# A change to a kernel

A Trainium2 kernel in raw Bass. Each change is traced through the code before it is run; then its result is given, and at the end why.

## The inputs

From the reference program:

~~~python
D_MODEL = 1024
BATCH = 1
SEQ = 512
DEPTH = 2
HEAD_DIM = 64
N_A_LAYERS = DEPTH // 2
N_B_LAYERS = DEPTH - N_A_LAYERS
MAIN_W = (3 * D_MODEL) // 4
DIFF_HEADS = MAIN_W // (2 * HEAD_DIM)
DIFF_W = DIFF_HEADS * 2 * HEAD_DIM
SB_HEADS = MAIN_W // HEAD_DIM
SB_W = SB_HEADS * HEAD_DIM
MEM_HEADS = 4
MEM_LEN = 256
MEM_W = D_MODEL - MAIN_W
MEM_HEAD_DIM = MEM_W // MEM_HEADS
MIX_W = DIFF_W + MEM_W
A_IN = 3 * DIFF_W + MEM_W + MIX_W
B_IN = SB_W + MEM_W + MIX_W
ROPE_DIM = HEAD_DIM // 4
ROPE_THETA = 500000.0
BLOCK = 128
EPS = 1e-6
CHUNK = 64
GM_WIDTH = 1024
GM_GROUPS = 4
GM_BLOCK = 128
MLA_HEADS = 8
MLA_NOPE = 128
MLA_ROPE = 64
MLA_VDIM = 128
MLA_QK_DIM = MLA_NOPE + MLA_ROPE
MLA_Q_RANK = 384
MLA_KV_RANK = 256
MLA_WIDTH = MLA_HEADS * MLA_VDIM
ROPE_THETA_2 = 10000.0
Q_BLOCK = 128
LRU_WIDTH = 1280
LRU_BLOCKS = 16
LRU_BW = LRU_WIDTH // LRU_BLOCKS
LRU_C = 8.0
CONV_W = 4
N_IN = sum(IN_SIZES)
_drawn_inputs = setup_inputs
def setup_inputs(seed=0):
    out = dict(first_inputs(seed))
    for name, value in second_inputs(seed + 1).items():
        if name != "x":
            out[name + "_2"] = value
    return out
def setup_inputs(seed=0):
    import zlib
    import numpy as np
    out = dict(_drawn_inputs(seed))
    spreads = {}
    factors = {'a_q_norm': 4.754,
     'a_k_norm': 4.111,
     'a_lambda_q1': 3.3,
     'a_lambda_k2': 8.0,
     'a_subln': 3.773,
     'kv_norm': 5.679,
     'b_norm': 5.498,
     'mem_norm': 8.0,
     'mem_q_norm': 8.0,
     'mem_k_norm': 8.0,
     'gm_ln_g_2': 40.288,
     'gm_ln_b_2': 42.424,
     'gm_bs_2': 36.8,
     'mla_q_norm_g_2': 23.371,
     'mla_kv_norm_g_2': 22.996,
     'lru_b_a_2': 64.0,
     'lru_b_x_2': 64.0,
     'post_norm_g_2': 23.032,
     'lru_conv_w_2': 4.9,
     'lru_conv_b_2': 8.0,
     'lru_w_a_2': 8.0,
     'lru_w_x_2': 8.0,
     'lru_lambda_2': 8.0,
     'w_proj_c_2': 4.444}
    for name, (base, spread) in spreads.items():
        noise = np.random.default_rng([zlib.crc32(name.encode()), seed]).standard_normal(out[name].shape)
        drawn = base * np.exp(spread * noise) if base else spread * noise
        out[name] = __import__('jax').numpy.asarray(drawn.astype(out[name].dtype))
    for name, factor in factors.items():
        out[name] = (out[name] * factor).astype(out[name].dtype)
    return out
~~~

## The kernel

This version passes the check below. Parts that the changes do not touch are left out, as marked.

~~~python
import math
import numpy as np
import concourse.bass as bass
from concourse import mybir
FP32 = mybir.dt.float32
FP32R = mybir.dt.float32r
INT32 = mybir.dt.int32
BF16 = mybir.dt.bfloat16
ACT = mybir.ActivationFunctionType
ALU = mybir.AluOpType
AX_X = mybir.AxisListType.X
P = 128
SEQ, DM = 512, 1024
KT = DM // P
TB = SEQ // P
HD = 64
# ... lines 17 to 21 left out
MH = 4
LAYERS = 2
LH = 8
QR, KVR = 3, 2
LW = 1280
LT = LW // P
LB = 80
# ... lines 29 to 39 stand in the diff
    out = []
    for l in range(2):
        out += names(f"mem{l}.k", 2) + names(f"mem{l}.v", 2)
    for s in ("a", "b"):
        if s == "a":
            out += names("a.q", MT) + names("a.k", MT) + names("a.v", 6)
        else:
# ... lines 47 to 49 left out
def branch_out(s, blocks):
    out, at = [], 0
    for d in range(KT):
        out.append(f"{s}.merge{d}")
        while at * 8 < blocks * (d + 1):
            out.append(f"{s}.proj{at}")
            at += 1
    return out
def layer_stream():
    out = names("cq", QR) + names("ckv", KVR) + ["kr"] + names("zb", LH) + names("uv", 2) + names("up", 7)
    out += branch_out("b", 8)
    out += names("gv", 8)
# ... lines 62 to 68 stand in the diff
SLOTS = NF + LAYERS * NL
def columns(parts):
    at, out = 0, {}
    for name, n in parts:
        out[name] = at
        at += n
    return out, at
FIRST_COLS, N_FIRST = columns([("a_norm", 8), ("kv_norm", 8), ("b_norm", 8), ("mem_norm", 16), ("a_q", 1),
                               ("a_k", 1), ("subln", 1), ("mem_q", 2), ("mem_k", 2), ("lam", 4)])
LAYER_COLS, N_LAYER = columns([("pre", 8), ("cq", QR), ("ckv", KVR), ("post", 8), ("conv", 4 * LT),
                               ("conv_b", LT), ("b_a", LT), ("b_x", LT), ("lam", LT)])
# ... lines 80 to 83 left out
class Signals:
# ... lines 85 to 88 left out
    def sem(self, kind):
        if kind not in self.sems:
            self.sems[kind] = self.nc.alloc_semaphore(f"{self.section}_{kind}")
            self.counts[kind] = 0
        return self.sems[kind]
    def mark(self, kind, *keys):
        sem = self.sem(kind)
        self.counts[kind] += 1
        for key in keys:
            self.plan[key, self.section] = (kind, self.counts[kind])
        return sem, 1
    def after(self, *key):
        if not self.rehearsed:
            return self.sem("rehearsal"), 1
        kind, count = self.rehearsed[key, self.section]
        return self.sem(kind), count
class Part:
    COUNTED = frozenset("job read sq sq_used sums sums_used std ln_var half_var_used std_used raw raw_used nrm nrm_used "
                        "turned turned_used gate gate_used score score_used max exp beta rest_of prob ptp pt unit mix "
# ... lines 108 to 112 left out
    def mark(self, kind, *keys):
        return self.signals.mark(kind, *[self.named(k) for k in keys])
    def after(self, *key):
        return self.signals.after(*self.named(key))
def build(nc, stream, x_in, mem_in, pos_in, const_in, tables_in, first_in, layer_in, rows_in, ws_in, out, plans):
    base = -(-nc.sbuf_base // 64) * 64
    cursor = [0]
    def place(name, at, shape, dt=FP32):
        size = int(np.prod(shape[1:]))
        assert base + 4 * (at + size) <= nc.sbuf_usable_end, name
        return nc.alloc_sbuf_tensor_at(name, shape, dt, offset=base + 4 * at)
    def sb(name, shape, dt=FP32):
        at = cursor[0]
        cursor[0] += -(-int(np.prod(shape[1:])) // 8) * 8
        return place(name, at, shape, dt)
# ... lines 128 to 135 left out
    lcols = sb("lcol", [P, LAYERS, N_LAYER])
    at_sq = cursor[0]
    sq = sb("sq", [P, 2, SEQ])
# ... lines 139 to 141 left out
    tmp = sb("tmp", [P, SEQ])
# ... lines 143 to 145 left out
    lam8 = sb("lam8", [P, 2, LT])
# ... lines 147 to 152 left out
    y = sb("y", [P, LT, 2, SEQ], FP32R)
    at_0 = cursor[0]
    at_1 = at_y + 2 * MT * SEQ + TB * MAIN
    km, vm = place("km", at_1, [P, 2, 2, MEM]), place("vm", at_1 + 1024, [P, 2, 2, MEM])
    qm, yf1 = place("qm", at_1 + 2048, [P, 2, SEQ]), place("yf1", at_1 + 3072, [P, KT, SEQ])
    memraw = place("memraw", at_1 + 7168, [P, KT, MEM])
    PT = 1664
    prob1, pt1 = place("prob1", at_raw, [P, 8, SEQ]), place("pt1", at_1 + 7168, [P, 2 * PT + 2 * P])
    pt3 = place("pt3", at_sq, [P, PT])
    q1, k1 = place("q1", at_y, [P, MT, SEQ]), place("k1", at_y + 3072, [P, MT, SEQ])
    v1 = place("v1", at_y + 6144, [P, TB, MAIN])
    yf2, kept = place("yf2", at_0, [P, KT, SEQ]), place("kept", at_0 + 4096, [P, SEQ])
    qr = place("qr", at_0 + 4608, [P, 4, SEQ])
    craw, prob2 = place("craw", at_0 + 6656, [P, QR + KVR, SEQ]), place("prob2", at_0 + 6656, [P, 4, SEQ])
    qn, kn = place("qn", at_h, [P, LH, SEQ]), place("kn", at_h + 4096, [P, LH, SEQ])
    pt2 = place("pt2", at_y, [P, 3 * PT])
    kr, v2 = place("kr", at_y + 5120, [P, SEQ]), place("v2", at_y + 5632, [P, TB, DM])
    merged = place("merged", at_0, [P, KT, SEQ])
    gv = place("gv", at_0 + 4608, [P, TB, DM])
    ws, bs = place("ws", at_0 + 8704, [P, 4, P]), place("bs", at_0 + 9216, [P, 4 * P])
# ... lines 173 to 178 stand in the diff
        return nc.alloc_psum_tensor(name, [P, SEQ], FP32)
    proj = [bank("proj0"), bank("proj1")]
    stat, turned = bank("stat"), bank("turned")
    score = [bank("score0"), bank("score1")]
    ptp, mix = bank("ptp"), bank("mix")
    apart = (score + proj, [ptp, turned])
    beside = (score + [turned, proj[1]], [ptp, ptp])
# ... lines 186 to 191 left out
    def lc(l, name, i=0):
        return lcols[:, l, LAYER_COLS[name] + i:LAYER_COLS[name] + i + 1]
# ... lines 194 to 199 left out
    layers_done = nc.alloc_semaphore("layers_done")
    cols_loaded = nc.alloc_semaphore("cols_loaded")
    rows_loaded = nc.alloc_semaphore("rows_loaded")
    stored = nc.alloc_semaphore("stored")
    signals = Signals(nc, "run", plans)
    first = Part(signals, "first")
    layers = [Part(signals, l) for l in range(LAYERS)]
# ... lines 207 to 212 stand in the diff
    def steps_of(kind):
        return [(t, e, i) for t, hs in enumerate(tiles_of(kind)) for i in range(TB) for e in range(len(hs))]
    def unit_of(kind, t, e):
        return t * len(tiles_of(kind)[0]) + e
    def lead(kind):
        return 3
    def run(kind, ahead, now, after):
        steps = steps_of(kind)
        for z in range(-max(d for _, d in ahead), len(steps) + max(d for _, d in after)):
# ... lines 222 to 240 left out
    def pt_cols(kind, u, kb, a, b):
        at = (SEQ if kind == "mem" else SEQ - P) * kb
        return pt_home(kind, u)[:, at + a:at + b]
    def pt_blocks(kind, u, i, nk):
        wide = SEQ if kind == "mem" else SEQ - P
        if nk == 1:
            return pt_home(kind, u)[:, i * P:i * P + P].unsqueeze(1)
        return pt_home(kind, u)[:, 0:nk * wide].rearrange("p (k q) -> p k q", k=nk)[:, :, i * P:i * P + P] \
            if i * P + P <= wide else pt_last(kind, u, nk, wide)
    def pt_last(kind, u, nk, wide):
        at = SEQ - wide
        return pt_home(kind, u)[:, at:at + nk * wide].rearrange("p (k q) -> p k q", k=nk)[:, :, wide - P:wide]
    def mix_of(kind, e):
        return stat if kind == "mla" and e else mix
# ... lines 255 to 262 left out
    class Counts:
        def __init__(self):
            self.n = dict.fromkeys(("job", "sq", "norm", "turn", "head", "step", "map", "unit", "tile", "gate"), 0)
        def next(self, what):
            self.n[what] += 1
            return self.n[what] - 1
    def sp_program(sp):
# ... lines 270 to 274 left out
        sp.dma_start(tmp[:, :].bitcast(INT32), pos_in[0:1, :].partition_broadcast(P)).then_inc(consts_loaded, 16)
# ... lines 276 to 284 left out
    def pool_program(pool):
        for p in range(SLOTS):
            pool.wait_ge(split_upper, p + 1)
            for a in range(0, SLOT, SLOT // 4):
                b = a + SLOT // 4
                ins = nc.gpsimd.tensor_tensor(lower[:, p % RING, a:b], raw_ring[:, p % RAWS, a:b],
                                              upper[:, p % RING, a:b].bitcast(FP32), ALU.subtract)
            ins.then_inc(split_lower, 1)
    def pe_program(pe):
        class Stream:
# ... lines 295 to 298 left out
            def slot(self, name):
                r = self.at[name] % RING
                return lambda a, b: (upper[:, r, a:b], lower[:, r, a:b])
            def need(self, name):
                p = self.at[name]
                if p not in self.seen:
                    assert p - self.gone < RING, name
                    self.seen.add(p)
                    pe.wait_ge(split_lower, p + 1)
            def finish(self, name):
                self.finish_at(self.at[name] + 1)
            def finish_at(self, p):
                self.done = p
        last_at = {}
        def hold(S, j, b):
            at = j % 2 if b < 2 else b
            if at in last_at:
                pe.wait_ge(*S.after("read", last_at[at]))
            last_at[at] = j
        def mm(o, lhsT, rhs, start, stop):
            return nc.tensor.matmul(o, lhsT, rhs, start=start, stop=stop)
        def products(o, lhsT, rhs, start, stop):
            first_ = nc.tensor.matmul(o, lhsT[0], rhs[0], start=start, stop=False)
            nc.tensor.matmul(o, lhsT[0], rhs[1], start=False, stop=False)
            return first_, nc.tensor.matmul(o, lhsT[1], rhs[0], start=False, stop=stop)
        def both(src, tile, a, b):
            return src[:, tile, 0, a:b], src[:, tile, 1, a:b]
        def release(W, ins):
            if W.done > W.gone:
                ins.then_inc(slots_used, W.done - W.gone)
                W.gone = W.done
        def job_units(S, C, W, pairs, cols=SEQ, at=None):
            j = C.next("job")
            at = j % 2 if at is None else at
            if at in last_at:
                pe.wait_ge(*S.after("read", last_at[at]))
            last_at[at] = j
            for n, (name, lhsT, rhs, key) in enumerate(pairs):
# ... lines 337 to 339 left out
                begun, ins = products(proj[at][:, 0:cols], lhsT, rhs, n == 0, n == len(pairs) - 1)
# ... lines 341 to 345 left out
            ins.then_inc(*S.mark("projected", ("job", j)))
        def job(S, C, W, pairs, cols=SEQ):
            for _ in job_units(S, C, W, pairs, cols):
                pass
# ... lines 350 to 355 left out
        def full(S, C, W, name, src, key, cols=SEQ, release_=True):
# ... lines 357 to 361 left out
        def tokens(S, C, W, slots, src, key, width, blocks, first_tile=0, reads=False):
            j0 = C.n["job"]
            per = SLOT // width
            for n, name in enumerate(slots):
                s = W.slot(name)
                W.need(name)
                for b in range(blocks):
# ... lines 369 to 371 left out
                    for k in range(per):
# ... lines 373 to 375 left out
                        begun, ins = products(o, both(src, tile, b * P, b * P + P), s(k * width, k * width + width),
# ... lines 377 to 379 left out
                    if n == len(slots) - 1:
                        ins.then_inc(*S.mark("projected", ("job", C.next("job"))))
                        plans["released", j0 + b] = W.gone
                    elif reads and b == blocks - 1:
                        ins.then_inc(*S.mark("tiles_read", ("tiles_read", n)))
                W.finish(name)
        def group(S, C, W, slots, src, key):
            j0 = C.n["job"]
            for k in range(KT):
                for b, name in enumerate(slots):
# ... lines 390 to 395 left out
                    begun, ins = products(token_bank(j0 + b, b)[:, :], s(k * P, k * P + P), both(src, k, 0, SEQ),
# ... lines 397 to 399 left out
                    if k == KT - 1:
                        ins.then_inc(*S.mark("projected", ("job", C.next("job"))))
                        plans["released", j0 + b] = W.gone
                        W.finish(name)
        def squares(S, C, weights, n, cols=SEQ, between=None):
# ... lines 405 to 409 left out
            for i in range(n):
# ... lines 411 to 413 left out
                pe.wait_ge(*S.after("sq", t))
                ins = mm(stat[:, 0:cols], weights, sq[:, t % 2, 0:cols], i == 0, i == n - 1)
                ins.then_inc(*S.mark("summed", ("sq_used", t), ("sums", m)))
        def turn(S, C, swap, n):
# ... lines 418 to 421 left out
            mm(turned[:, :], swap, nrm[:, n % 2, :], True, True).then_inc(*S.mark("turned", ("turned", m)))
        def heads(S, C, W, jobs, rotate, cols=SEQ, together=None):
# ... lines 424 to 448 left out
        def attention(S, C, kind, score_ops, value, after=(), gates=None):
# ... lines 450 to 452 left out
            for j in (1, 2):
                pe.wait_ge(*S.after("read", C.n["job"] - j))
            if C.n["turn"]:
                pe.wait_ge(*S.after("turned_used", C.n["turn"] - 1))
            def scores(z, t, e, i):
                if e:
                    return
                n, opened = keys(kind, i), []
# ... lines 461 to 466 left out
                for y_ in range(len(opened[0][1])):
                    for b, ops, mask in opened:
                        ins = mm(scores4[b % 4][:, 0:n], *ops[y_], y_ == 0, y_ == len(ops) - 1 and mask is None)
                        if mask is None:
                            ins.then_inc(*S.mark("scored", ("score", b)))
# ... lines 472 to 475 left out
            def now(z, t, e, i):
# ... lines 477 to 482 left out
                for kb in range(keys(kind, i) // P):
                    ins = nc.tensor.transpose(ptps[s % 2][:, kb * P:kb * P + P], src[:, kb * P:kb * P + P],
                                              c("ident"))
                ins.then_inc(*S.mark("transposed", ("ptp", s)))
# ... lines 487 to 493 left out
            late = []
            def mixing():
# ... lines 496 to 502 left out
                for kb in range(nk):
                    q0 = 0 if kind == "mem" else kb * P
                    for e in heads_:
                        u = u0 + unit_of(kind, t, e)
                        o = mix_of(kind, e)[0 if kind == "mla" else HD * e:P if width == P else HD * e + HD, q0:SEQ]
                        ins = mm(o, value(t, e, kb), pt_cols(kind, u, kb, q0, SEQ), kb == 0, kb == nk - 1)
                ins.then_inc(*S.mark("mixed", *[("unit", u0 + unit_of(kind, t, e)) for e in heads_], ("mix", tile)))
# ... lines 510 to 517 left out
        S, C = first, Counts()
        W = Stream()
# ... lines 520 to 572 left out
        for l in range(LAYERS):
# ... lines 574 to 587 left out
            def up(n0, n, first_in_):
                pairs = []
# ... lines 590 to 607 left out
            W.finish("up6")
# ... lines 609 to 611 left out
            def mla_ops(t, e, i, m, n):
                hd, lo = 2 * t + e, HD * e
                return [(qn[:, hd, i * P:i * P + P], kn[:, hd, 0:n]),
                        (qr[lo:lo + HD, t, i * P:i * P + P], kr[lo:lo + HD, 0:n])], mask_of("chunk")
            pe.wait_ge(*S.after("sums_used", C.n["norm"] - 1))
            attention(S, C, "mla", mla_ops, lambda t, e, kb: v2[:, kb, (2 * t + e) * P:(2 * t + e) * P + P])
            pe.wait_ge(*S.after("mix_used", C.n["tile"] - 1))
            def out_and_merge(s, blocks):
                for d in range(KT):
                    full(S, C, W, f"{s}.merge{d}", h, (lambda k: ("h2", k)) if s == "b" and d == 0 else None, release_=False)
                    pairs = []
                    for k in range(blocks):
                        n = blocks * d + k
                        w = W.slot(f"{s}.proj{n // 8}")
                        pairs.append((f"{s}.proj{n // 8}", w(n % 8 * P, n % 8 * P + P), both(y, k, 0, SEQ),
                                      ("y", s, k) if d == 0 else None))
                    job(S, C, W, pairs)
                    after = [f"{s}.proj{blocks * (d + 1) // 8}", f"{s}.merge{d + 1}"] if d < KT - 1 else []
                    W.finish_at(min([W.at[n] for n in after] or [W.at[f"{s}.proj{blocks - 1}"] + 1]))
# ... lines 631 to 633 left out
            def mixed_tokens(d):
# ... lines 635 to 638 left out
                for half in range(2):
                    row = bs_halves[0:1, half, d // 2 * P:d // 2 * P + P]
                    mm(score[d % 2][:, :].rearrange("p (n q) -> p n q", n=TB), one_row[0:1, :],
                       row.unsqueeze(1).broadcast_to((1, TB, P)), half == 0, False)
                for n in range(TB):
                    if d == 0:
                        pe.wait_ge(*S.after("gv", n))
                    ins = mm(score[d % 2][:, n * P:n * P + P], gv[:, n, d * P:d * P + P], ws[:, d // 2, :], False, n == TB - 1)
                ins.then_inc(*S.mark("scored", ("mixed_tokens", d)))
            for d in range(KT):
                full(S, C, W, f"u{d}", h, None)
                full(S, C, W, f"za{d}", h, None)
                if d:
                    mixed_tokens(d - 1)
            mixed_tokens(KT - 1)
# ... lines 654 to 676 stand in the diff
                squares(S, C, c("ones"), KT)
    def act_program(act):
        loaded = [None]
        def tables(name="natural_log_exp_and_others"):
            if loaded[0] != name:
                nc.scalar.preload_act_table_set(name)
                loaded[0] = name
# ... lines 684 to 691 left out
        def next_job(S, C):
            j = C.next("job")
            feed(plans["released", j] + RING)
            return j
        def squares(S, C, srcs, scale, cols=SEQ, jobs=False):
            if jobs:
                next_job(S, C)
            for i, (src, key) in enumerate(srcs):
                if jobs and i + 1 < len(srcs):
                    next_job(S, C)
                t = C.next("sq")
# ... lines 703 to 706 left out
                nc.scalar.activation(sq[:, t % 2, 0:cols], src, ACT.Square).then_inc(*S.mark("squared", ("sq", t)))
            root(S, C, scale, cols)
        def root(S, C, scale, cols=SEQ):
            m = C.next("norm")
            act.wait_ge(*S.after("sums", m))
            if m >= 2:
                act.wait_ge(*S.after("std_used", m - 2))
            tables()
            nc.scalar.activation(std[:, m % 2, 0:cols], stat[:, 0:cols], ACT.Ln, bias=small[:, 0:1], scale=scale)\
# ... lines 716 to 718 left out
            nc.scalar.activation(half_var[:, 0:cols], stat[:, 0:cols], ACT.Identity, bias=small[:, 1:2], scale=-0.5 * scale)\
# ... lines 720 to 723 left out
        def heads(S, C, n, cols=SEQ, together=False):
            for i in range(n + 1):
                if i < n:
                    j, k, t = next_job(S, C), C.next("head"), C.next("sq")
                    bank_ = token_bank(j, i if together and i < 4 else 0)
# ... lines 729 to 731 left out
                    nc.scalar.activation(raw[:, k % 2, 0:cols], bank_[:, 0:cols], ACT.Copy)\
# ... lines 733 to 735 left out
                    nc.scalar.activation(sq[:, t % 2, 0:cols], bank_[:, 0:cols], ACT.Square)\
                        .then_inc(*S.mark("squared", ("sq", t), ("read", j)))
                if i:
                    root(S, C, 1.0 / HD, cols)
        def take(S, C, dst, func=ACT.Copy, cols=SEQ, keys_=(), waits=(), block=0, bank_=None, used=True, **more):
            j = next_job(S, C)
            if func != ACT.Copy:
                loaded[0] = None
            act.wait_ge(*S.after("job", j))
            for key in waits:
                act.wait_ge(*S.after(*key))
            src = token_bank(j, block) if bank_ is None else bank_
            nc.scalar.activation(dst, src[:, 0:cols], func, **more)\
                .then_inc(*S.mark("taken", *([("read", j)] if used else []), *keys_))
        def take_gate(S, C, func, block=0):
            g = C.next("gate")
            take(S, C, gate[:, g % 2, :], func, keys_=[("gate", g)], block=block,
                 waits=[("gate_used", g - 2)] if g >= 2 else [])
        def attention(S, C, kind, after=((lambda t: None, 1),), gates=None):
# ... lines 755 to 759 left out
            def free(s):
                if s >= 4:
                    act.wait_ge(*S.after("ptp", s - 4))
# ... lines 763 to 770 left out
            def exps(z, t, e, i):
# ... lines 772 to 774 left out
                for m in range(maps(kind)):
                    b = b0 + z * maps(kind) + m
                    act.wait_ge(*S.after("max", b))
                    nc.scalar.activation(prob(s, m)[:, 0:n], scores4[b % 4][:, 0:n], ACT.Exp,
                                         bias=small[:, 16 + b % 4:17 + b % 4], scale=scale,
                                         accum_out=small[:, 20 + b % 4:21 + b % 4])\
                        .then_inc(*S.mark("exps", ("exp", b), ("score_used", b)))
            def now(z, t, e, i):
                s, u = C.next("step"), u0 + unit_of(kind, t, e)
                act.wait_ge(*S.after("ptp", s))
# ... lines 785 to 797 left out
            if kind in ("stick", "mem"):
                act.wait_ge(*S.after("std_used", C.n["norm"] - 1))
# ... lines 800 to 802 left out
        S, C = first, Counts()
# ... lines 804 to 809 left out
        nc.scalar.activation(small[:, 10:12], ptp[:, 0:2], ACT.Exp).then_inc(*S.mark("lam_exps", ("lam_exps",)))
# ... lines 811 to 817 left out
        for l, s in enumerate("ab"):
# ... lines 819 to 831 left out
            def mix_square(t):
                k = C.next("sq")
                act.wait_ge(*S.after("mix", t))
                if k >= 2:
                    act.wait_ge(*S.after("sq_used", k - 2))
                nc.scalar.activation(sq[:, k % 2, :], mix[:, :], ACT.Square)\
                    .then_inc(*S.mark("squared", ("sq", k)))
# ... lines 839 to 854 left out
        for l in range(LAYERS):
            S, loaded[0] = layers[l], None
            for n in range(QR + KVR):
                j, t = next_job(S, C), C.next("sq")
                bank_ = token_bank(j, n if n < 4 else 0)
                act.wait_ge(*S.after("job", j))
                nc.scalar.activation(craw[:, n, :], bank_[:, :], ACT.Copy)\
# ... lines 862 to 864 left out
                nc.scalar.activation(sq[:, t % 2, :], bank_[:, :], ACT.Square)\
                    .then_inc(*S.mark("squared", ("sq", t), ("read", j)))
# ... lines 867 to 869 left out
            def take_head():
                k = C.next("head")
                take(S, C, nrm[:, k % 2, :], keys_=[("nrm", k)], waits=[("nrm_used", k - 2)] if k >= head0 + 2 else [])
            take_head()
            for t in range(LH):
                take(S, C, yf2[:, t, :], ACT.Silu, keys_=[("silu", "b", t)])
            for g in range(2):
                for b in range(TB):
                    take(S, C, v2[:, b, g * 512:g * 512 + 512], keys_=[("values_ready",)], block=b)
            for t in range(LH // 2):
                take_head()
            for t in range(LH):
                take(S, C, qn[:, t, :])
            for t in range(LH):
                take(S, C, kn[:, t, :], keys_=[("heads_ready",)])
            attention(S, C, "mla")
            def out_and_merge():
                for d in range(KT):
                    take_gate(S, C, ACT.Sigmoid)
# ... lines 889 to 894 left out
            for g in range(2):
                for b in range(TB):
                    take(S, C, gv[:, b, g * 512:g * 512 + 512], keys_=[("gv_raw", b, g)], block=b)
            for b in range(TB):
                act.wait_ge(*S.after("gv_var", b))
                loaded[0] = None
                nc.scalar.activation(small[:, 34 + 4 * b:35 + 4 * b], small[:, 33 + 4 * b:34 + 4 * b], ACT.Sqrt,
                                     bias=small[:, 0:1]).then_inc(*S.mark("gv_root", ("gv_std", b)))
            for d in range(KT):
                take(S, C, raw[:, d % 2, :], keys_=[("u", d)], waits=[("u_used", d - 2)] if d >= 2 else [])
# ... lines 905 to 907 left out
            for t in range(LT):
                take(S, C, xpad[:, t % 2, 3:3 + SEQ], keys_=[("xraw", t)],
                     waits=[("xraw_used", t - 2)] if t >= 2 else [("u_used", KT - 1)])
            tables()
            lam = lcols[:, l, LAYER_COLS["lam"]:LAYER_COLS["lam"] + LT]
            nc.scalar.activation(lam8[:, 0, :], lam, ACT.Abs).then_inc(*S.mark("rates", ("rate0",)))
            act.wait_ge(*S.after("rate0"))
            nc.scalar.activation(lam8[:, 0, :], lam8[:, 0, :], ACT.Exp, scale=-1.0).then_inc(*S.mark("rates", ("rate1",)))
# ... lines 916 to 925 stand in the diff
                act.wait_ge(*S.after("gx", t))
                nc.scalar.activation(late[:, t, 0, :], state[:, t, :], ACT.Exp, scale=lam8[:, 1, t:t + 1])\
                    .then_inc(*S.mark("decay", ("a2", t)))
                act.wait_ge(*S.after("a2", t))
                nc.scalar.activation(state[:, t, :], state[:, t, :], ACT.Exp, scale=lam8[:, 0, t:t + 1])\
                    .then_inc(*S.mark("decay", ("a", t)))
            for t in range(LT):
                loaded[0] = None
                act.wait_ge(*S.after("rest", t))
                nc.scalar.activation(late[:, t, 0, :], late[:, t, 0, :], ACT.Sqrt)\
                    .then_inc(*S.mark("decay", ("mult", t)))
            for t in range(LT):
                take_gate(S, C, ACT.Silu, block=t if t < 4 else 0)
            out_and_merge()
            for d in range(KT):
                j, t = next_job(S, C), C.next("sq")
# ... lines 942 to 946 left out
                nc.scalar.activation(sq[:, t % 2, :], proj[j % 2][:, :], ACT.Square)\
                    .then_inc(*S.mark("squared", ("sq", t), ("read", j)))
            root(S, C, 1.0 / DM)
            if l < LAYERS - 1:
                squares(S, C, [(x[:, k, :], ("x", k)) for k in range(KT)], 1.0 / DM)
    def dve_program(dve):
        chain = [0]
        def link(S, ins, *keys_):
            chain[0] += 1
            ins.then_inc(*S.mark("vector", ("v", chain[0]), *keys_))
            dve.wait_ge(*S.after("v", chain[0]))
        step = link
        def inverse(S, C, cols=SEQ):
            m = C.next("norm")
# ... lines 961 to 969 left out
        def split(S, dst, src, *keys_):
            link(S, nc.vector.tensor_copy(dst[:, 0, :], src))
            link(S, nc.vector.tensor_tensor(dst[:, 1, :], src, dst[:, 0, :].bitcast(FP32), ALU.subtract), *keys_)
        def norm_in(S, C, dst, src, gain, tag, inv=None, cols=SEQ, keep=None, free=None):
            m, s = inv or inverse(S, C, cols)
            if keep is not None:
                link(S, nc.vector.tensor_copy(keep, s), ("std_used", m))
# ... lines 977 to 988 left out
            link(S, nc.vector.tensor_copy(kept[:, :], r), ("std_used", m))
        def rotate(S, C, n, dst, *keys_):
            m = C.next("turn")
            t = nrm[:, n % 2, :]
            dve.wait_ge(*S.after("turned", m))
# ... lines 994 to 996 left out
        def heads(S, C, dsts, gains, rotated, ready, cols=SEQ):
# ... lines 998 to 1009 left out
        def attention(S, C, kind, finish, aside=lambda z: None, gates=False):
# ... lines 1011 to 1063 left out
        def gated(S, dst, tile, *key):
            dve.wait_ge(*S.after("mix", tile))
            dve.wait_ge(*S.after("silu", *key))
            link(S, nc.vector.tensor_tensor(dst, mix[:, :], dst, ALU.mult), ("mix_used", tile))
        def gated_pair(S, t, tile):
            dve.wait_ge(*S.after("mix", tile))
# ... lines 1070 to 1073 left out
        S, C = first, Counts()
# ... lines 1075 to 1115 left out
        for l, s in enumerate("ab"):
# ... lines 1117 to 1122 left out
            else:
                inv = norm_in(S, C, h, x, lambda k: fc("kv_norm", k), ("kv",), keep=gate[:, 0, :])
                C.n["job"] += MT + 2 * TB
                last = C.n["job"] - 1
# ... lines 1127 to 1161 left out
        for l in range(LAYERS):
# ... lines 1163 to 1199 left out
            def out_and_merge(s):
                for d in range(KT):
# ... lines 1202 to 1208 left out
                    if s == "b":
                        step(S, nc.vector.tensor_tensor(merged[:, d, :], proj[j % 2][:, :], gate[:, g % 2, :], ALU.mult),
                             ("read", j), ("gate_used", g), ("merged", d))
                    else:
                        link(S, nc.vector.tensor_tensor(tmp[:, :], proj[j % 2][:, :], gate[:, g % 2, :], ALU.mult),
                             ("read", j), ("gate_used", g))
                        link(S, nc.vector.tensor_tensor(merged[:, d, :], merged[:, d, :], tmp[:, :], ALU.add),
# ... lines 1216 to 1218 left out
            link(S, nc.vector.memset(ws[HD:P, :, 0:HD], 0.0))
# ... lines 1220 to 1238 left out
            for d in range(KT):
# ... lines 1240 to 1243 left out
                link(S, nc.vector.tensor_tensor(tmp[:, :], score[d % 2][:, :], raw[:, d % 2, :], ALU.mult),
                     ("mixed_used", d), ("u_used", d))
                dve.wait_ge(*S.after("gate", g))
                link(S, nc.vector.tensor_tensor(tmp[:, :], tmp[:, :], gate[:, g % 2, :], ALU.mult), ("gate_used", g))
                split(S, y[:, d, :, :], tmp[:, :], ("y", "a", d))
            out_and_merge("a")
            link(S, nc.vector.memset(xpad[:, :, 0:3], 0.0), ("xpad_zero",))
            for t in range(LT):
                C.next("job")
                dve.wait_ge(*S.after("xraw", t))
                src, dst = xpad[:, t % 2, :], tmp[:, :]
                link(S, nc.vector.tensor_scalar(dst, src[:, 0:SEQ], lc(l, "conv", t), lc(l, "conv_b", t), ALU.mult, ALU.add))
                for k in range(1, 4):
                    link(S, nc.vector.scalar_tensor_tensor(out=dst, in0=src[:, k:k + SEQ], scalar=lc(l, "conv", LT * k + t),
                                                           in1=dst, op0=ALU.mult, op1=ALU.add),
                         *([("xraw_used", t)] if k == 3 else []))
                split(S, y[:, t, :, :], dst, ("xc", t))
            dve.wait_ge(*S.after("rate2"))
            lam = lcols[:, l, LAYER_COLS["lam"]:LAYER_COLS["lam"] + LT]
            link(S, nc.vector.tensor_scalar(lam8[:, 1, :], lam, -1.0, 0.0, ALU.mult, ALU.max))
            link(S, nc.vector.tensor_tensor(lam8[:, 0, :], lam8[:, 0, :], lam8[:, 1, :], ALU.add))
            link(S, nc.vector.tensor_scalar(lam8[:, 1, :], lam8[:, 0, :], -16.0, None, ALU.mult))
            link(S, nc.vector.tensor_scalar(lam8[:, 0, :], lam8[:, 0, :], -8.0, None, ALU.mult), ("rates",))
            j0 = C.n["job"]
# ... lines 1268 to 1277 stand in the diff
                link(S, nc.vector.tensor_scalar(m, m, -1.0, 1.0, ALU.mult, ALU.add))
                step(S, nc.vector.tensor_scalar(m, m, 0.0, None, ALU.max), ("rest", t))
            for t in range(LT):
                C.next("job")
                g = C.next("gate")
                dve.wait_ge(*S.after("mult", t))
                gx = late[:, t, 1, :]
                link(S, nc.vector.tensor_tensor(gx, gx, late[:, t, 0, :], ALU.mult))
                link(S, nc.vector.tensor_tensor_scan(state[:, t, :], state[:, t, :], gx, 0.0, ALU.mult, ALU.add))
                dve.wait_ge(*S.after("gate", g))
                link(S, nc.vector.tensor_tensor(tmp[:, :], state[:, t, :], gate[:, g % 2, :], ALU.mult),
                     ("gate_used", g))
                split(S, y[:, t, :, :], tmp[:, :], ("y", "c", t))
# ... lines 1291 to 1294 left out
            for d in range(KT):
                dve.wait_ge(*S.after("wo", d))
                link(S, scaled(mixed[:, d, :], mixed[:, d, :], lc(l, "post", d), sd))
                step(S, nc.vector.tensor_tensor(x[:, d, :], x[:, d, :], mixed[:, d, :], ALU.add), ("x", d), ("std_used", m))
            if l < LAYERS - 1:
                next_norm(S, C)
        dve.sem_inc(layers_done, 1)
    with nc.Block() as block:
        @block.sync
        def _(sp):
            sp_program(sp)
        @block.gpsimd
        def _(pool):
            pool_program(pool)
        @block.tensor
        def _(pe):
            pe_program(pe)
        @block.scalar
        def _(act):
            act_program(act)
        @block.vector
        def _(dve):
            dve_program(dve)
def constants():
    f = np.float32
    const = np.zeros((P, N_CONST), f)
    def put(name, a):
        const[:, CONST_COLS[name]:CONST_COLS[name] + a.shape[1]] = a
    i = np.arange(P)
    put("ident", np.eye(P, dtype=f))
    put("ones", np.ones((P, P), f))
    put("heads", (i[:, None] // HD == i[None] // HD).astype(f))
    swap = np.zeros((P, P), f)
    for a in range(P):
        if a % HD < 16:
            swap[a, a // HD * HD + (a % HD + 8) % 16] = 1
    put("swap_a", swap)
    put("swap_b", (i[None] == (i // HD * HD + (i % HD + 32) % HD)[:, None]).astype(f))
    put("causal", np.where(i[:, None] >= i[None], 0, NEG).astype(f))
    put("strict", np.where(i[:, None] > i[None], 0, NEG).astype(f))
# ... lines 1335 to 1340 left out
    tables = np.stack([np.cos(ang), np.sin(ang) * np.where(i % HD < 32, -1, 1)[:, None]], 1).astype(f)
    return const, tables
def full_tiles(w):
    n = w.shape[1] // P
    return w.reshape(KT, P, n, P).transpose(2, 1, 0, 3).reshape(n, P, SLOT)
def token_tiles(w):
    k, n = w.shape
    per = SLOT // n
    return w.reshape(k // P // per, per, P, n).transpose(0, 2, 1, 3).reshape(-1, P, SLOT)
def packed(blocks):
    out = np.zeros((-(-len(blocks) // 8), P, 8, P), np.float32)
    for n, b in enumerate(blocks):
        out[n // 8, :, n % 8] = b
    return out.reshape(-1, P, SLOT)
def cols(*vectors):
    return np.concatenate([np.asarray(v).reshape(-1, P).T for v in vectors], 1)
def lay_out(a):
    f = {}
    def put(into, prefix, tiles):
        for n, t in enumerate(tiles):
            into[f"{prefix}{n}"] = t
    for l in range(2):
        w = a["mem_w_kv"][l]
        put(f, f"mem{l}.k", full_tiles(w[:, :256]))
        put(f, f"mem{l}.v", token_tiles(w[:, 256:]))
    win, kv, bin_ = a["a_w_in"][0], a["w_kv_shared"], a["b_w_in"][0]
    both_maps = lambda w: w.reshape(DM, 2, DH, HD).transpose(0, 2, 1, 3).reshape(DM, 768)
    put(f, "a.q", full_tiles(both_maps(win[:, :768])))
    put(f, "a.k", full_tiles(both_maps(win[:, 768:1536])))
    put(f, "a.v", np.concatenate([token_tiles(win[:, 1536:2048]), token_tiles(win[:, 2048:2304])]))
    put(f, "a.qm", full_tiles(win[:, 2304:2560]))
    put(f, "a.gate", full_tiles(win[:, 2560:]))
    put(f, "a.out", full_tiles(a["a_w_out"][0]))
    put(f, "b.k", full_tiles(kv[:, :768]))
    put(f, "b.v", np.concatenate([token_tiles(kv[:, 768:1280]), token_tiles(kv[:, 1280:])]))
    put(f, "b.q", full_tiles(bin_[:, :768]))
    put(f, "b.qm", full_tiles(bin_[:, 768:1024]))
    put(f, "b.gate", full_tiles(bin_[:, 1024:]))
    put(f, "b.out", full_tiles(a["b_w_out"][0]))
    stream = [f[n] for n in FIRST]
    sizes = (1024, 1024, 1024, 384, 256, 64, 1024, 1280, 1280, 1024, 1024, 1024)
    for l in range(LAYERS):
        f = {}
        u, v, za, cq, ckv, kr, zb, xc, zc, ga, gb, gc = np.split(a["w_in_2"][l], np.cumsum(sizes)[:-1], axis=1)
        put(f, "cq", full_tiles(cq))
        put(f, "ckv", full_tiles(ckv))
        f["kr"] = full_tiles(np.concatenate([kr, kr], 1))[0]
        uq = a["mla_w_uq_2"][l].reshape(QR, P, LH, 192)
        ukv = a["mla_w_ukv_2"][l].reshape(KVR, P, LH, 256)
        for g in range(2):
            f[f"uv{g}"] = ukv[:, :, 4 * g:4 * g + 4, 128:].transpose(1, 0, 2, 3).reshape(P, SLOT)
        blocks = [uq[k, :, 2 * t:2 * t + 2, 128:].reshape(P, P) for t in range(LH // 2) for k in range(QR)]
        blocks += [uq[k, :, t, :128] for t in range(LH) for k in range(QR)]
        blocks += [ukv[k, :, t, :128] for t in range(LH) for k in range(KVR)]
        put(f, "up", packed(blocks))
        put(f, "zb", full_tiles(zb))
# ... lines 1397 to 1416 stand in the diff
        put(f, "wo", full_tiles(a["w_out_2"][l]))
        stream += [f[n] for n in LAYER]
    twice = lambda v: np.concatenate([v, v])
    first_cols = cols(a["a_norm"][0], a["kv_norm"], a["b_norm"][0], a["mem_norm"], twice(a["a_q_norm"][0]),
                      twice(a["a_k_norm"][0]), a["a_subln"][0], twice(a["mem_q_norm"][0]), twice(a["mem_q_norm"][1]),
# ... lines 1422 to 1429 stand in the diff
                         np.broadcast_to(a["gm_bs_2"][:, None], (LAYERS, P, 4, P))], 2)
    const, tables = constants()
    return {
        "stream": np.stack(stream),
        "x_in": a["x"][0].reshape(SEQ, KT, P).transpose(2, 1, 0),
        "mem_in": a["mem"][0].reshape(MEM, KT, P).transpose(2, 1, 0),
        "pos_in": a["positions"].astype(np.int32),
        "const_in": const, "tables_in": tables, "first_in": first_cols, "layer_in": layer_cols,
# ... lines 1438 to 1442 left out
def kernel(**inputs):
    import concourse.bacc as bacc
    from concourse.bass_utils import run_bass_kernel_spmd
    arrays = {n: np.ascontiguousarray(v) for n, v in lay_out({n: np.asarray(v) for n, v in inputs.items()}).items()}
    plans = {}
    for _ in range(2):
        nc = bacc.Bacc("TRN2", target_bir_lowering=False, num_devices=1)
        aps, out = make(nc, arrays)
        build(nc, *aps, out, plans)
    r = run_bass_kernel_spmd(nc, [arrays], core_ids=[0])
    return r.results[0]["out"].transpose(2, 1, 0).reshape(1, SEQ, DM)
~~~

## The check

Each version is built for the chip and then run in the instruction-level simulator with its race detector on. The run must end, and the outputs must be finite and agree with the reference within bounds. A version can fail by a data race, a semaphore race, a deadlock, NaN or inf, wrong values, a read of memory that it has not written, or a refusal by the build. The simulator fills memory that was never written with NaN and refuses most reads of bytes that still belong to an earlier tile. The race detector takes semaphore waits and drains, with what follows from them, as order. Queue order serves between TensorE's matmuls and transposes, except in the row-tile case below; on another engine it does not order a compute instruction's write after an earlier compute instruction's read, whatever the distance. It also counts as data races, when nothing orders them, two engines on one PSUM bank and 32-partition quadrant, reads included; two matmuls from different row tiles of one tiling mode into one bank and quadrant; and two Pool instructions in which different Q7 cores both read or both write the same 16 partitions, the cores being counted from each operand's start partition. A wait on an engine's compute instruction covers its earlier compute instructions. Most reads of SBUF or PSUM bytes last written under another tensor's name are refused, padding included.

## Change 1, to the kernel above

~~~diff
--- before.py
+++ after.py
@@ -29,11 +29,18 @@
 EPS = 1e-6
 LAMBDA_INIT = 0.8 - 0.6 * math.exp(0.0)
 SLOT = 1024
+TERMS = [(0, 0), (0, 1), (1, 0)]
 RAWS, RING = 2, 5
 NEG = -1.0e30
-GATE_BLOCKS = [(i, o) for o in range(LT) for i in range(LT)
-               if any(max(i * P, b * LB) < min(i * P + P, b * LB + LB)
-                      and max(o * P, b * LB) < min(o * P + P, b * LB + LB) for b in range(LW // LB))]
+def lru_channel(t, p):
+    at, k = 8 * (t // 5), t % 5
+    if k == 4:
+        return (at + 4 + p // 32) * LB + 48 + p % 32
+    if k % 2:
+        return (at + k) * LB + p if p < LB else (at + 4 + k) * LB + p - LB
+    return (at + 4 + k) * LB + p if p < 48 else (at + k) * LB + p - 48
+LRU = np.array([lru_channel(t, p) for t in range(LT) for p in range(P)])
+ACROSS = [(0, 0), (1, 0), (0, 2), (1, 2)]
 def names(prefix, n):
     return [f"{prefix}{i}" for i in range(n)]
 def first_stream():
@@ -62,7 +69,7 @@
     for c in range(KT):
         out += [f"u{c}", f"za{c}"]
     out += branch_out("a", 8)
-    out += names("xc", LT) + names("lg", 7) + names("zc", LT) + branch_out("c", LT)
+    out += names("xc", LT) + names("lg", 4) + names("zc", LT) + branch_out("c", LT)
     return out + names("wo", KT)
 FIRST, LAYER = first_stream(), layer_stream()
 NF, NL = len(FIRST), len(LAYER)
@@ -173,6 +180,7 @@
     bs_halves, one_row = place("bs_halves", at_raw + 1024, [P, 2, 4 * P], FP32R), place("one_row", at_var, [P, P], FP32R)
     rows = place("rows", at_y + 8 * 2 * SEQ, [P, 2, DM])
     xpad, state = place("xpad", at_raw, [P, 2, 1024]), place("state", at_0 + 4608, [P, LT, SEQ])
+    ig = place("ig", at_sq, [P, 4, SEQ])
     late = place("late", at_y, [P, LT, 2, SEQ])
     mixed = place("mixed", at_0 + 4608, [P, KT, SEQ])
     def bank(name):
@@ -207,6 +215,8 @@
     N_CONSTS = 6
     def token_bank(j, b):
         return proj[j % 2] if b < 2 else score[b - 2]
+    def lru_bank(j, n):
+        return token_bank(j, n % 8) if n % 8 < 4 else [ptp, mix, turned, stat][n - 4]
     def tiles_of(kind):
         return {"diff": [[u] for u in range(DH)], "stick": [[2 * t, 2 * t + 1] for t in range(MT)],
                 "mem": [[2 * t, 2 * t + 1] for t in range(2)], "mla": [[2 * t, 2 * t + 1] for t in range(LH // 2)]}[kind]
@@ -654,23 +664,62 @@
             out_and_merge("a", KT)
             for t in range(LT):
                 full(S, C, W, f"xc{t}", h, None)
-            for t in range(LT):
-                mine = [n for n, (_, o) in enumerate(GATE_BLOCKS) if o == t]
+            def lru_gates(half):
+                def block(k):
+                    name = f"lg{2 * half + k // 8}"
+                    W.need(name)
+                    return W.slot(name)(k % 8 * P, k % 8 * P + P)
+                def opened(n):
+                    j = C.next("job")
+                    hold(S, j, n if n < 8 else n - 8)
+                    return j, lru_bank(j, n)[:, :]
+                t0 = 5 * half
                 for g in range(2):
-                    at = 2 * mine[0] + g * len(mine)
-                    pairs = []
-                    for k, n in enumerate(mine):
-                        w = W.slot(f"lg{(at + k) // 8}")
-                        pairs.append((f"lg{(at + k) // 8}", w((at + k) % 8 * P, (at + k) % 8 * P + P), both(y, GATE_BLOCKS[n][0], 0, SEQ),
-                                      ("xc", GATE_BLOCKS[n][0])))
-                    job(S, C, W, pairs)
-                    if (at + len(mine)) // 8 > at // 8:
-                        W.finish(f"lg{(at + len(mine)) // 8 - 1}")
-            W.finish("lg6")
+                    jobs = []
+                    for k in range(4):
+                        w = block(5 * g + k)
+                        jobs.append(opened(4 * g + k))
+                        if g == 0:
+                            pe.wait_ge(*S.after("xc", t0 + k))
+                        begun, _ = products(jobs[k][1], w, both(y, t0 + k, 0, SEQ), True, False)
+                        if k == 0:
+                            release(W, begun)
+                        plans["released", jobs[k][0]] = W.gone
+                    w = block(5 * g + 4)
+                    if g == 0:
+                        pe.wait_ge(*S.after("xc", t0 + 4))
+                    for term, (u, v) in enumerate(TERMS):
+                        for k, (j, bank_) in enumerate(jobs):
+                            rows_ = slice(32 * k, 32 * k + 32)
+                            ins = mm(bank_, w[u][rows_, :], y[rows_, t0 + 4, v, :], False, term == 2)
+                            if term == 2:
+                                ins.then_inc(*S.mark("projected", ("job", j)))
+                W.finish(f"lg{2 * half}")
+                jobs = [opened(8), opened(9)]
+                for g, (j, bank_) in enumerate(jobs):
+                    begun, _ = products(bank_, block(10 + g), both(y, t0 + 4, 0, SEQ), True, False)
+                    if g == 0:
+                        release(W, begun)
+                    plans["released", j] = W.gone
+                for n, (g, k) in enumerate(ACROSS):
+                    w = block(12 + n)
+                    for term, (u, v) in enumerate(TERMS):
+                        for low in range(2):
+                            rows_ = slice(HD * low, HD * low + HD)
+                            j, bank_ = jobs[(g + low) % 2]
+                            last = n == 3 and term == 2
+                            ins = mm(bank_, w[u][rows_, :], y[rows_, t0 + k + low, v, :], False, last)
+                            if last:
+                                ins.then_inc(*S.mark("projected", ("job", j)))
+                W.finish(f"lg{2 * half + 1}")
+            for half in range(2):
+                lru_gates(half)
             group(S, C, W, names("zc", 4), h, None)
             for t in range(4, LT):
                 full(S, C, W, f"zc{t}", h, None)
             out_and_merge("c", LT)
+            for at in range(4, 8):
+                pe.wait_ge(*S.after("read", last_at.pop(at)))
             squares(S, C, c("ones"), KT,
                     between=lambda d: full(S, C, W, f"wo{d}", h, (lambda k: ("merged", k)) if d == 0 else None))
             if l < LAYERS - 1:
@@ -916,10 +965,17 @@
             act.wait_ge(*S.after("rate1"))
             nc.scalar.activation(lam8[:, 0, :], lam8[:, 0, :], ACT.Ln, bias=1.0).then_inc(*S.mark("rates", ("rate2",)))
             act.wait_ge(*S.after("rates"))
-            for t in range(LT):
-                take(S, C, state[:, t, :], ACT.Sigmoid, keys_=[("r", t)], bias=lc(l, "b_a", t))
-                take(S, C, sq[:, t % 2, :], ACT.Sigmoid, keys_=[("ig", t)], waits=[("gx", t - 2)] if t >= 2 else [],
-                     bias=lc(l, "b_x", t))
+            act.wait_ge(*S.after("std_used", C.n["norm"] - 1))
+            for half in range(2):
+                t0 = 5 * half
+                for n in range(10):
+                    t = t0 + (n % 4 if n < 8 else 4)
+                    bank_ = lru_bank(C.n["job"], n)
+                    if n in (0, 1, 2, 3, 8):
+                        take(S, C, state[:, t, :], ACT.Sigmoid, keys_=[("r", t)], bias=lc(l, "b_a", t), bank_=bank_)
+                    else:
+                        take(S, C, ig[:, t % 4, :], ACT.Sigmoid, keys_=[("ig", t)],
+                             waits=[("gx", t - 4)] if t >= 4 else [], bias=lc(l, "b_x", t), bank_=bank_)
             tables()
             for t in range(LT):
                 act.wait_ge(*S.after("r", t))
@@ -1268,10 +1324,10 @@
             C.n["job"] += 2 * LT
             for t in range(LT):
                 dve.wait_ge(*S.after("ig", t))
-                dve.wait_ge(*S.after("job", j0 + 2 * min(t + 1, LT - 1) + 1))
+                dve.wait_ge(*S.after("job", j0 + 10 * (t // 5) + 9))
                 link(S, nc.vector.tensor_tensor(tmp[:, :], y[:, t, 0, :].bitcast(FP32), y[:, t, 1, :].bitcast(FP32),
                                                 ALU.add))
-                link(S, nc.vector.tensor_tensor(late[:, t, 1, :], sq[:, t % 2, :], tmp[:, :], ALU.mult), ("gx", t))
+                link(S, nc.vector.tensor_tensor(late[:, t, 1, :], ig[:, t % 4, :], tmp[:, :], ALU.mult), ("gx", t))
             for t in range(LT):
                 m = late[:, t, 0, :]
                 dve.wait_ge(*S.after("a2", t))
@@ -1397,20 +1453,25 @@
         put(f, "gv", np.concatenate([token_tiles(v[:, :512]), token_tiles(v[:, 512:])]))
         put(f, "u", full_tiles(u))
         put(f, "za", full_tiles(za))
-        put(f, "xc", full_tiles(xc))
-        put(f, "zc", full_tiles(zc))
-        wide = []
-        for name in ("lru_w_a_2", "lru_w_x_2"):
-            w = np.zeros((LW, LW), np.float32)
-            for b in range(LW // LB):
-                w[b * LB:b * LB + LB, b * LB:b * LB + LB] = a[name][l, b]
-            wide.append(w)
+        put(f, "xc", full_tiles(xc[:, LRU]))
+        put(f, "zc", full_tiles(zc[:, LRU]))
         blocks = []
-        for t in range(LT):
+        for half in range(2):
+            at = [slice(P * (5 * half + t), P * (5 * half + t) + P) for t in range(5)]
+            wide = []
+            for name in ("lru_w_a_2", "lru_w_x_2"):
+                w = np.zeros((LW, LW), np.float32)
+                for b in range(LW // LB):
+                    w[b * LB:b * LB + LB, b * LB:b * LB + LB] = a[name][l, b]
+                wide.append(w[LRU][:, LRU])
             for w in wide:
-                blocks += [w[i * P:i * P + P, o * P:o * P + P] for i, o in GATE_BLOCKS if o == t]
+                blocks += [w[at[t], at[t]] for t in range(4)]
+                blocks.append(np.concatenate([w[at[4], at[t]][32 * t:32 * t + 32] for t in range(4)], 0))
+            blocks += [w[at[4], at[4]] for w in wide]
+            blocks += [np.concatenate([wide[(g + low) % 2][at[k + low], at[4]][HD * low:HD * low + HD] for low in range(2)], 0)
+                       for g, k in ACROSS]
         put(f, "lg", packed(blocks))
-        for s, g, w in (("a", ga, a["w_proj_a_2"][l]), ("b", gb, a["w_proj_b_2"][l]), ("c", gc, a["w_proj_c_2"][l])):
+        for s, g, w in (("a", ga, a["w_proj_a_2"][l]), ("b", gb, a["w_proj_b_2"][l]), ("c", gc, a["w_proj_c_2"][l][LRU])):
             put(f, s + ".merge", full_tiles(g))
             n = w.shape[0] // P
             put(f, s + ".proj", packed([w[k * P:k * P + P, d * P:d * P + P] for d in range(KT) for k in range(n)]))
@@ -1422,8 +1483,8 @@
                       twice(a["mem_k_norm"][0]), twice(a["mem_k_norm"][1]), twice(a["a_lambda_q1"][0]),
                       twice(a["a_lambda_k1"][0]), twice(a["a_lambda_q2"][0]), twice(a["a_lambda_k2"][0]))
     layer_cols = np.stack([cols(a["pre_norm_g_2"][l], a["mla_q_norm_g_2"][l], a["mla_kv_norm_g_2"][l],
-                                a["post_norm_g_2"][l], a["lru_conv_w_2"][l], a["lru_conv_b_2"][l], a["lru_b_a_2"][l],
-                                a["lru_b_x_2"][l], a["lru_lambda_2"][l]) for l in range(LAYERS)], 1)
+                                a["post_norm_g_2"][l], a["lru_conv_w_2"][l][:, LRU], a["lru_conv_b_2"][l][LRU], a["lru_b_a_2"][l][LRU],
+                                a["lru_b_x_2"][l][LRU], a["lru_lambda_2"][l][LRU]) for l in range(LAYERS)], 1)
     rows = np.stack([np.stack([a["gm_ln_g_2"][l], a["gm_ln_b_2"][l]]) for l in range(LAYERS)])
     rows = np.broadcast_to(rows[:, None], (LAYERS, P, 2, DM))
     ws = np.concatenate([a["gm_ws_2"].transpose(0, 3, 1, 2),
~~~

### Trace

1. Hunks, in order.
- `TERMS`, `lru_channel`, `LRU` and `ACROSS` replace `GATE_BLOCKS`.
- The stream has 4 `lg` slots, not 7.
- `ig` `[P, 4, SEQ]` is placed at `at_sq`.
- `lru_bank` maps n to proj0, proj1, score0, score1, ptp, mix, turned, stat.
- PE: `lru_gates(half)` opens ten jobs with K=128, K=32 and K=64 matmuls. Waits on `last_at` 4..7 follow `out_and_merge("c")`.
- ACT: a wait on `std_used`, then ten takes a half into `state` or `ig`.
- DVE: a wait on job `j0 + 10 * (t // 5) + 9`, and a read of `ig`.
- Host: permuted channels, 16 blocks a half.

2. The permutation, half 0, with 80-wide blocks b0..b7. Tile 0 holds b4[0:48], then b0. Tile 1 holds b1, then b5[0:48]. Tile 2 holds b6[0:48], then b2. Tile 3 holds b3, then b7[0:48]. Tile 4 holds b4..b7[48:80], 32 partitions each. All 640 channels appear once.

3. Are all products present?
- Output tile k<4 needs tile k and rows 32k..32k+32 of tile 4. Block `5 * g + 4` stacks exactly those rows, and PE slices `slice(32 * k, 32 * k + 32)`.
- Output tile 4 needs itself (blocks 10, 11) and the partial blocks. These lie in partitions 0..47 of tiles 0 and 2 and in 80..127 of tiles 1 and 3, so `low` 0 takes tile k and `low` 1 takes tile k+1.
- Bank 8 (g=0 weights) gets (0,0,low 0) tile 0, (1,0,low 1) tile 1, (0,2,low 0) tile 2, (1,2,low 1) tile 3. The host index `wide[(g + low) % 2]` equals the job index. Bank 9 mirrors this.
- The block count is 10+2+4=16, two slots a half, four in all. The arithmetic agrees.

4. Banks of jobs 8 and 9. `lru_bank(j, 8)` has 8 % 8 = 0, so it returns `token_bank(j, 0)` = `proj[j % 2]`. Jobs j0+8 and j0+9 differ in parity and so take proj0 and proj1. `hold(S, j, n - 8)` waits on `read` of jobs j0 and j0+1. ACT marks those reads after the g=0 term-2 matmuls, which are issued earlier, so there is no cycle.

5. Row tiles of the K=32 loop. For each term, k=0..3 write `jobs[k]`, which are four different banks, both for g=0 and for g=1. Within `lru_gates`, bank k only receives row tile k in this mode, beside its full-array products in another mode. The rule on row tiles of one mode is not met here.

6. Row tiles of the K=64 loop. The target is `jobs[(g + low) % 2]`, with rows `slice(HD * low, HD * low + HD)`. Call the banks A = jobs[0] and B = jobs[1].
- n=0, g=0: each term issues rows 0..63 into A, then rows 64..127 into B. The last two are (term 2, low 0, A) and (term 2, low 1, B).
- n=1, g=1: low 0 goes to B, and low 1 goes to A.
- The matmul straight after (n=0, term 2, rows 64..127, B) is therefore (n=1, term 0, rows 0..63, B). It has the same bank, the same 64-row mode and the other row tile. Both write 128 output partitions, so all four quadrants.
- The next one, rows 64..127 into A, follows rows 0..63 into A from two instructions earlier.

7. Does any wait separate them? Between n=0 and n=1 the only call is `w = block(12 + n)`, which runs `W.need(name)`. Blocks 12..15 lie in `lg{2 * half + 1}`. That slot was first needed at `block(5 * g + k)` with g=1, k=3 (index 8). `need` emits its wait only `if p not in self.seen`, so nothing is emitted now. In any case that wait is on a Pool semaphore, not on a PE matmul. The only `then_inc` in the loop is under `if last`, at n=3, and no `pe.wait_ge` stands inside the loop. The Trainium skill, page "PSUM — Partial Sum Buffer", states that different row tiles must not access one bank at the same time, that software has to synchronise them, and that such writes raised the collision error on trn2. The check denies queue order across row tiles and counts this pair as a race. The swap recurs at n=1→2 and n=2→3, in both halves and both layers, on every schedule.

8. Does something fail earlier? The first use of ptp, mix, turned and stat (n=4..7, half 0, layer 0) finds no `last_at` entry for 4..7.
- PE waited on `mix_used` of the last tile after the `mla` attention.
- It then waited on many `read` marks from ACT takes and on DVE's `xc` marks, and a wait on an engine's compute instruction covers its earlier compute instructions. The earlier ACT and DVE reads of these banks precede those marks.
- The later `squares` into stat is guarded by the new `last_at.pop(at)` waits. This closes.

9. `ig` over `at_sq`, 2048 floats. `sq` is 1024 floats, and the buffers after it are placed in lines that are left out. The new `std_used` wait, and ACT's wait on `rates`, a DVE mark after the convolution, order the first `ig` writes after earlier DVE reads. `state` and `ig` are both written under their own names before DVE reads them. Whether `tmp` falls inside `ig` depends on the omitted sizes, and the first `ig` take waits on job j0+4.

10. `ig` slot reuse and deadlock.
- ACT in half 0 writes r0..r3, ig0..ig3, r4, then ig4 into slot 0 after `gx` 0.
- DVE's `gx` 0 needs `ig` 0 and job j0+9. That job needs reads of j0 and j0+1, which come earlier. No cycle.
- Half 1: ig5..ig8 use slots 1, 2, 3, 0 and wait on `gx` 1..4. ig9 uses slot 1 and waits on `gx` 5, which needs job j0+19. That needs reads of j0+10 and j0+11, both taken before.
- `late` overlays `y`. DVE writes tile t only after job +9 of its half, and matmuls complete in order, so every PE read of those tiles is done.

11. Legality. Operands start at partitions 0, 32, 64 and 96, with lhsT and rhs on the same rows. The Trainium skill, page "TensorE: Matmul & The Clock Gate", allows those four tile positions. Whether the builder restricts FP32R operands further, the Trainium skill does not say. Each bank's first matmul has `start=True`, and no second start falls in an open group.

12. Weighing. The values, counts and slot waits close. A refusal at build over the tiled FP32R operands is possible, but no printed line shows one. The fault of steps 6 and 7 is certain: in layer 0, half 0, at the change from `ACROSS` entry 0 to entry 1, rows 64..127 and rows 0..63 write one `proj` bank with no wait between them. The forecast is a data race of the PSUM bank kind.

Verdict before the run: it fails with a data race (chance of passing: 14 in 100).

### Result

The version failed with a data race.

~~~text
PsumBankConflict: PSUM bank conflict (core 0): PE WRITE(proj1) and the earlier PE WRITE(proj1) both use PSUM bank 1, partitions 0-31, and nothing orders them: the earlier instruction is PE instruction #5093 and engine PE is only synchronized with PE instructions through #5055. PSUM collision: two Tensor Engine matmuls from different row tiles (stationary operands at SBUF partitions 64 and 0, tiling mode 64x128) write the same PSUM bank quadrant (partitions 0-127 and 0-127) without ordering. The PE array runs different row tiles of one tiling mode concurrently; on trn2 this is NRT error 1004 (PSUM_COLLISION) at 4 or more fp32 columns per matmul and silently wrong sums at 1-2 columns.
Prior Instruction I-8990 :  PE Matmult out=[dt.float32@proj1_set:[[512, 128], [1, 512]]] in=[dt.float32r@y_68_set+656384:[[10240, 64], [1, 512]], dt.float32r@lower_51_set+328192:[[5120, 64], [1, 128]]] start_tensor_calc=False stop_tensor_calc=False tile_size=(64, 128) tile_position=(64, 0) 
Current Instruction I-8991 :  PE Matmult out=[dt.float32@proj1_set:[[512, 128], [1, 512]]] in=[dt.float32r@y_68_set:[[10240, 64], [1, 512]], dt.float32r@upper_50_set+640:[[5120, 64], [1, 128]]] start_tensor_calc=False stop_tensor_calc=False tile_size=(64, 128) tile_position=(0, 0) 
~~~

## Trying a fix

Steps 6 and 7 already found this: instructions I-8990 (rows 64..127) and I-8991 (rows 0..63), both 64x128 into proj1, are the turn from one `ACROSS` entry to the next. A repair can put a completion wait at every such turn.

~~~diff
--- before.py
+++ after.py
@@ -704,4 +704,6 @@
                 for n, (g, k) in enumerate(ACROSS):
                     w = block(12 + n)
+                    if n:
+                        pe.wait_ge(*S.after("across", half, n - 1))
                     for term, (u, v) in enumerate(TERMS):
                         for low in range(2):
@@ -712,4 +714,6 @@
                             if last:
                                 ins.then_inc(*S.mark("projected", ("job", j)))
+                            elif term == 2 and low:
+                                ins.then_inc(*S.mark("across", ("across", half, n)))
                 W.finish(f"lg{2 * half + 1}")
             for half in range(2):
~~~

The last matmul of entries 0, 1 and 2 now signals, and PE waits for it before the next entry swaps the row tiles. Within an entry each bank keeps one row tile. The signal is issued before its wait, so no cycle arises. One more semaphore is needed, and the new key rests on the left-out `named`, which already takes three-part keys. A later fault, likely around `ig` and its unprinted neighbours, may still show. Chance of passing: 79 in 100.

The patched version passed the check.

The run confirms that the pair of steps 6 and 7 was the only fault the check met; the patched version was not run on a chip. The patch cures it: PE waits for the last matmul of entries 0, 1 and 2 before the row tiles swap banks. It gives up the overlap of matmuls across those three turns in each half. A wait or an explicit drain is needed only at the turns that the order of `ACROSS` leaves: with both g=0 entries before both g=1 entries, each half would have one turn instead of three. The forecast's doubts about `named` and `ig` rested on left-out lines; neither raised an error.

## Why change 1 failed

The rule stands in the message and in the Trainium skill, page "PSUM — Partial Sum Buffer": different row tiles of one tiling mode must not write one bank and quadrant at once, and queue order does not separate them. Before the change every gate product used all 128 rows, so no row tiles existed here and queue order served. A chip would be harmed too: that page reports error 1004 at 4 or more fp32 columns, and these matmuls write 512.

The trace in hindsight. Steps 6 and 7 decided it. Two details were false, and neither bears on the verdict. At the end of step 6, the write of rows 64..127 into A comes three instructions after the write of rows 0..63 into A, with two matmuls between. In step 10, a wait on job +9 does not cover every PE read: in the last entry, g=1, `low` 0 closes `jobs[1]` (job +9), and then `low` 1 closes `jobs[0]` (job +8) with one more matmul that reads `y[rows_, t0 + 3, 0, :]`. That does no harm: DVE's `gx` writes only `late[:, t, 1, :]`, and ACT writes `late[:, t, 0, :]` only after its takes, which wait on job +8 too. The patched version keeps this order. Step 9 rested on left-out lines for what `ig` overlaps, and step 8 on left-out lines for the last earlier readers of ptp, mix, turned and stat. The patched version keeps `ig`, `lru_bank` and the 32-row loop, so the check accepts them. The doubt of step 11 is settled for the build: the run reached the 64-row FP32R matmuls. The trace named no second fault.

To carry over. When a change splits matmuls into 32- or 64-row tiles, list for each PSUM bank and quadrant the row tile of each successive matmul of that mode, across loop boundaries too. Wherever the row tile changes, look for a PE wait on the completion of the earlier matmul or of a later one, or for a drain, before the new row tile writes.
